# A change to a kernel

A Trainium2 kernel in Tile. Each change is traced through the code before it is run; then its result is given, and at the end why.

## The inputs

From the reference program:

~~~python
D_MODEL = 1024
BATCH = 1
SEQ = 512
DEPTH = 1
GRID_W = 64
CTX_LEN = 256
HEAD_DIM = 64
ROPE_BASE = 10000.0
EPS = 1e-6
BLK = 128
A_HEADS = 8
A_KV_HEADS = 2
WINDOW = 128
SSM_HEADS = 16
SSM_HEADDIM = 64
SSM_INNER = SSM_HEADS * SSM_HEADDIM
SSM_GROUPS = 2
SSM_STATE = 128
SSM_CONV = 3
SSM_CHUNK = 128
SSM_BC = SSM_GROUPS * SSM_STATE
SSM_XBC = SSM_INNER + 2 * SSM_BC
C_HEADS = 8
C_KV_HEADS = 2
D_FF = 2816
FFN_CONV = 3
A_Q_W = A_HEADS * HEAD_DIM
A_KV_W = A_KV_HEADS * HEAD_DIM
C_Q_W = C_HEADS * HEAD_DIM
C_KV_W = C_KV_HEADS * HEAD_DIM
IN_WIDTH = (A_Q_W + 2 * A_KV_W) + (SSM_INNER + SSM_XBC + 2 * SSM_HEADS) + (C_Q_W + 2 * C_KV_W) + 3 * D_MODEL
kernel_name = 'hybrid_swa_ssd_gridattn_convffn_prefix'
_drawn_inputs = setup_inputs
def setup_inputs(seed: int = 0) -> dict:
    key = jax.random.key(seed)
    ks = jax.random.split(key, 32)
    f32 = jnp.float32
    def nrm(k, shape, scale):
        return jax.random.normal(k, shape, f32) * scale
    d = D_MODEL
    dt0 = jnp.exp(jax.random.uniform(ks[11], (DEPTH, 2, SSM_HEADS), f32, math.log(1e-3), math.log(1e-1)))
    return {
        'x': nrm(ks[0], (BATCH, SEQ, d), 1.0),
        'c': nrm(ks[1], (BATCH, d), 1.0),
        'ctx': nrm(ks[2], (BATCH, CTX_LEN, d), 1.0),
        'c_ctx': nrm(ks[3], (d,), 1.0),
        'w_mod': nrm(ks[4], (DEPTH, d, 6 * d), 0.5 * d ** -0.5),
        'b_mod': nrm(ks[5], (DEPTH, 6 * d), 0.02),
        'norm1': 1.0 + nrm(ks[6], (DEPTH, d), 0.05),
        'norm2': 1.0 + nrm(ks[7], (DEPTH, d), 0.05),
        'w_in': nrm(ks[8], (DEPTH, d, IN_WIDTH), d ** -0.5),
        'a_sink': nrm(ks[9], (DEPTH, A_HEADS), 0.5),
        'ssm_conv_w': nrm(ks[10], (DEPTH, SSM_CONV, SSM_XBC), SSM_CONV ** -0.5),
        'ssm_conv_b': nrm(ks[12], (DEPTH, SSM_XBC), 0.02),
        'ssm_A_log': jnp.log(jax.random.uniform(ks[13], (DEPTH, 2, SSM_HEADS), f32, 1.0, 16.0)),
        'ssm_dt_bias': dt0 + jnp.log(-jnp.expm1(-dt0)),
        'ssm_D': 1.0 + nrm(ks[14], (DEPTH, SSM_HEADS), 0.1),
        'ssm_norm': 1.0 + nrm(ks[15], (DEPTH, SSM_INNER), 0.05),
        'c_q_norm': 1.0 + nrm(ks[16], (DEPTH, HEAD_DIM), 0.05),
        'c_k_norm': 1.0 + nrm(ks[17], (DEPTH, HEAD_DIM), 0.05),
        'w_oa': nrm(ks[18], (DEPTH, A_Q_W, d), A_Q_W ** -0.5),
        'w_ob': nrm(ks[19], (DEPTH, SSM_INNER, d), SSM_INNER ** -0.5),
        'w_oc': nrm(ks[20], (DEPTH, C_Q_W, d), C_Q_W ** -0.5),
        'w_out': nrm(ks[21], (DEPTH, d, d), d ** -0.5),
        'ffn_w_up': nrm(ks[22], (DEPTH, d, D_FF), d ** -0.5),
        'ffn_w_gate': nrm(ks[23], (DEPTH, d, D_FF), d ** -0.5),
        'ffn_conv_w': nrm(ks[24], (DEPTH, FFN_CONV, D_FF), FFN_CONV ** -0.5),
        'ffn_conv_b': nrm(ks[25], (DEPTH, D_FF), 0.02),
        'ffn_w_down': nrm(ks[26], (DEPTH, D_FF, d), D_FF ** -0.5),
        'final_norm': 1.0 + nrm(ks[27], (d,), 0.05),
    }
def setup_inputs(seed=0):
    import zlib
    import numpy as np
    out = dict(_drawn_inputs(seed))
    spreads = {}
    factors = {'ctx': 3.911,
     'norm1': 4.273,
     'norm2': 3.5,
     'a_sink': 8.0,
     'ssm_conv_b': 8.0,
     'ssm_D': 200.0,
     'ssm_norm': 6.69,
     'c_q_norm': 8.0,
     'c_k_norm': 8.0,
     'ffn_conv_b': 8.0}
    for name, (base, spread) in spreads.items():
        noise = np.random.default_rng([zlib.crc32(name.encode()), seed]).standard_normal(out[name].shape)
        drawn = base * np.exp(spread * noise) if base else spread * noise
        out[name] = jnp.asarray(drawn.astype(out[name].dtype))
    for name, factor in factors.items():
        out[name] = (out[name] * factor).astype(out[name].dtype)
    return out
~~~

## The kernel

This version passes the check below. Parts that the changes do not touch are left out, as marked.

~~~python
import heapq
from bisect import insort as _insort
import numpy as np
import concourse.bass as bass
import concourse.tile as tile
from concourse import mybir
F32 = mybir.dt.float32
F32R = mybir.dt.float32r
AF = mybir.ActivationFunctionType
ALU = mybir.AluOpType
AX = mybir.AxisListType
PSUM = bass.MemoryType.PSUM
DRAM = bass.MemoryType.DRAM
EPS = 1e-6
NEG = -1.0e30
_COLS = {}
_n = 0
for _name, _w in (("cc", 16), ("norm1", 8), ("norm2", 8), ("ssmn", 8), ("bm1", 16), ("bm2", 16),
                  ("xw", 36), ("xb", 12), ("fw", 66), ("fb", 22), ("sel", 2), ("mhalf", 12)):
    _COLS[_name] = (_n, _n + _w)
    _n += _w
NCOLS = _n
_ROWS = {}
# ... lines 24 to 27 left out
NROWS = _n
_MATS = ["ident", "U", "Lo", "SL", "SU", "ones", "mL", "mR"]
KINDS = list(range(12))
def insort(lst, item):
    _insort(lst, item, key=lambda x: x[0])
class _View:
    def __init__(self, t, ops, sh, lo, hi, dtype):
        self.t, self.ops, self.sh, self.lo, self.hi, self.dtype = t, ops, sh, lo, hi, dtype
    @property
    def shape(self):
        return [self.hi - self.lo] + list(self.sh.shape)
    def _then(self, op, sh, lo=None, hi=None, dtype=None):
        return _View(self.t, self.ops + [op], sh, self.lo if lo is None else lo, self.hi if hi is None else hi, dtype or self.dtype)
    def __getitem__(self, key):
        key = key if isinstance(key, tuple) else (key,)
        if self.t.dram:
            return self._then(("get", key), self.sh)
        lo, hi, _ = key[0].indices(self.hi - self.lo)
        return self._then(("get", key), self.sh[key[1:]], self.lo + lo, self.lo + hi)
    def bitcast(self, dt):
        return self._then(("call", "bitcast", (dt,), {}), self.sh, dtype=dt)
    def unsqueeze(self, d):
        return self._then(("call", "unsqueeze", (d,), {}), np.expand_dims(self.sh, d - 1))
    def broadcast_to(self, shape):
        return self._then(("call", "broadcast_to", (shape,), {}), np.broadcast_to(self.sh, shape[1:]))
    def rearrange(self, pat, **kw):
        def side(x):
            out, grp = [], None
            for w in x.replace("(", " ( ").replace(")", " ) ").split():
                if w == "(":
                    grp = []
                elif w == ")":
                    out.append(grp)
                    grp = None
                elif grp is None:
                    out.append([w])
                else:
                    grp.append(w)
            return out[1:]
        if self.t.dram:
            return self._then(("call", "rearrange", (pat,), kw), self.sh)
        l, r = (side(x) for x in pat.split("->"))
        size = dict(kw)
        for n, grp in zip(self.sh.shape, l):
            known = int(np.prod([size[w] for w in grp if w in size]))
            for w in grp:
                if w not in size:
                    size[w] = n // known
        flat = [w for grp in l for w in grp]
        sh = self.sh.reshape([size[w] for w in flat]).transpose([flat.index(w) for grp in r for w in grp])
        sh = sh.reshape([int(np.prod([size[w] for w in grp])) for grp in r])
        return self._then(("call", "rearrange", (pat,), kw), sh)
    def real(self):
        v = self.t.got
        for op in self.ops:
            v = v[op[1]] if op[0] == "get" else getattr(v, op[1])(*op[2], **op[3])
        return v
    def span(self):
        return self.lo, self.hi, int(self.sh.min()), int(self.sh.max())
class _Tile:
    def __init__(self, pool, shape, dt, tag, bufs, name):
        self.pool, self.shape, self.dt, self.tag, self.bufs, self.name = pool, shape, dt, tag, bufs, name
        self.got, self.ops, self.left = None, [], 0
        self.log = []
        self.dram = pool.kw.get("space") == DRAM
    def make(self):
        self.got = self.pool.got.tile(self.shape, self.dt, tag=self.tag, name=self.name, bufs=self.bufs)
class _Pool:
    def __init__(self, kw, cost):
        self.kw, self.got, self.cm, self.tiles = kw, None, None, []
        self.open = self.close = None
class _Op:
    __slots__ = ("eng", "fn", "dur", "key", "deps", "users", "need", "tiles", "first", "ready", "start", "end", "lat", "got", "what")
class Plan:
    def __init__(self, tc):
        self.tc, self.nc = tc, tc.nc
        self.ops, self.prio, self.side, self.lane, self.n = [], 0, 0, "", 0
        self.queue, self.hold = {}, set()
        self.pools, self.lastpool = [], None
        nc = tc.nc
        self.act, self.dve, self.gps, self.pe, self.sp = (_Eng(self, e, n) for e, n in (
            (nc.scalar, "act"), (nc.vector, "dve"), (nc.gpsimd, "pool"), (nc.tensor, "pe"), (nc.sync, "dma")))
    def op(self, eng, fn, dur, reads, writes, lat=0.0, rmw=False):
        o = _Op()
        o.eng, o.fn, o.dur, o.key, o.lat = eng, fn, dur, (self.prio if eng == "pe" else self.side, len(self.ops)), lat
        o.deps, o.users, o.tiles, o.ready, o.start, o.end = set(self.hold), [], set(), 0.0, None, None
        for views, wr in ((reads, False), (writes, True)):
            for v in views:
                t = v.t
                o.tiles.add(t)
                dram = t.dram
                a, b, c, d = v.span()
                if t.pool.kw.get("space") == PSUM:
                    a, b, c, d = 0, 128, c // 512 * 512, d // 512 * 512 + 511
                keep = []
                for (q, w, s) in t.log:
                    hit = s[0] < b and a < s[1] and s[2] <= d and c <= s[3]
                    if dram:
                        hit = w and not wr
                    if hit and (wr or w):
                        o.deps.add(q)
                    if not (hit and wr and not dram and a <= s[0] and s[1] <= b and c <= s[2] and s[3] <= d):
                        keep.append((q, w, s))
                keep.append((o, wr, (a, b, c, d)))
                t.log = keep
        o.deps.discard(o)
        for t in o.tiles:
            o.deps.add(t.pool.open)
            if not t.ops:
                t.q.append(t)
            t.ops.append(o)
        self.ops.append(o)
        return o
    def pool(self, **kw):
        p = _Pool(kw, None)
        def enter():
            p.cm = self.tc.tile_pool(**kw)
            p.got = p.cm.__enter__()
        p.open = self.op("none", enter, 0.0, [], [])
        if self.lastpool:
            p.open.deps.add(self.lastpool)
        self.lastpool = p.open
        return p
    def shut(self, p):
        o = self.op("none", lambda: p.cm.__exit__(None, None, None), 0.0, [], [])
        for t in p.tiles:
            o.deps.update(t.ops)
        o.deps.add(self.lastpool)
        self.lastpool = o
    def tile(self, p, shape, dt, tag, bufs, lane=None):
        self.n += 1
        lane = self.lane if lane is None else lane
        t = _Tile(p, list(shape), dt, tag, p.kw["bufs"] if bufs is None else bufs, f"{tag}_{self.n}")
        p.tiles.append(t)
        t.q = self.queue.setdefault((id(p), tag, lane), [])
        t.lane = (id(p), tag, lane)
        t.cap = CAPS.get((tag, lane), 99)
        t.grp = (id(p), tag) if (tag, lane) in HOLD else None
        return _View(t, [], np.arange(int(np.prod(shape[1:]))).reshape(shape[1:]) if not t.dram else np.zeros(1, int), 0, shape[0], dt)
    def run(self):
        for o in self.ops:
            o.need = len(o.deps)
            for d in o.deps:
                d.users.append(o)
        for o in self.ops:
            for t in o.tiles:
                t.left += 1
        ready = {e: [] for e in ("act", "dve", "pool", "pe", "dma", "none")}
        free = {e: 0.0 for e in ready}
        used = {}
        order, ev, now, seq = [], [], 0.0, 0
        for o in self.ops:
            if o.need == 0:
                insort(ready[o.eng], (o.key, o))
        while True:
            moved = True
            while moved:
                moved = False
                for e in ready:
                    if not ready[e] or free[e] > now + 1e-9:
                        continue
                    blocked = set()
                    for i, (_, o) in enumerate(ready[e]):
                        fresh = [t for t in o.tiles if t.left > 0 and t.got is None]
                        tags = {}
                        for t in fresh:
                            tags.setdefault((id(t.pool), t.tag), []).append(t)
                        ok = True
                        for g, ts_ in tags.items():
                            if g in blocked or used.get(g, 0) + len(ts_) > ts_[0].bufs:
                                ok = False
                                blocked.add(g)
                            elif any(t not in t.q[:len(ts_)] or used.get(t.lane, 0) >= t.cap or (t.grp and used.get((t.grp, "H"), 0) >= 3) for t in ts_):
                                ok = False
                        if not ok:
                            continue
                        for g, ts_ in tags.items():
                            used[g] = used.get(g, 0) + len(ts_)
                            for t in ts_:
                                t.got = True
                                t.q.remove(t)
                                used[t.lane] = used.get(t.lane, 0) + 1
                                if t.grp:
                                    used[t.grp, "H"] = used.get((t.grp, "H"), 0) + 1
                        del ready[e][i]
                        o.start = now
                        free[e] = now + o.dur
                        o.end = now + o.dur + o.lat
                        seq += 1
                        heapq.heappush(ev, (o.end, seq, 0, o))
                        if o.lat:
                            heapq.heappush(ev, (free[e], seq, 2, None))
                        order.append(o)
                        moved = True
                        break
            if not ev:
                break
            now = ev[0][0]
            while ev and ev[0][0] <= now + 1e-9:
                _, _, kind, o = heapq.heappop(ev)
                if kind == 0:
                    for t in o.tiles:
                        t.left -= 1
                        if t.left == 0:
                            used[(id(t.pool), t.tag)] -= 1
                            used[t.lane] -= 1
                            if t.grp:
                                used[t.grp, "H"] -= 1
                    for u in o.users:
                        u.need -= 1
                        hop = HOP.get((o.eng, u.eng), 0.0)
                        u.ready = max(u.ready, now + hop)
                        if u.need == 0:
                            if u.ready <= now + 1e-9:
                                insort(ready[u.eng], (u.key, u))
                            else:
                                seq += 1
                                heapq.heappush(ev, (u.ready, seq, 1, u))
                elif kind == 1:
                    insort(ready[o.eng], (o.key, o))
        if len(order) != len(self.ops):
            held = {}
            for o in self.ops:
                for t in o.tiles:
                    if t.got and t.left:
                        held.setdefault(t.tag, set()).add((t.lane[2], t.name, t.left, tuple(x.key for x in t.ops if x.end is None)[:3]))
            stuck = [(e, o.key, [(t.tag, t.lane[2]) for t in o.tiles if not t.got]) for e, r in ready.items() for _, o in r[:6]]
            raise RuntimeError(f"the plan stops at {len(order)} of {len(self.ops)} at {now}:\n" + "\n".join(map(str, stuck)) + "\n" + "\n".join(
                f"{k}: {v}" for k, v in held.items() if k in {x[0] for q in stuck for x in q[2]}))
        for o in self.ops:
            for t in o.tiles:
                t.got = None
        for o in order:
            for t in sorted(o.tiles, key=lambda t: t.name):
                if t.got is None:
                    t.make()
            o.got = o.fn()
        self.length = now
HOP = {("dve", "dve"): 0.127, ("act", "act"): 0.13, ("pool", "pool"): 0.1, ("pe", "act"): 0.2, ("pe", "dve"): 0.2, ("act", "pe"): 0.27, ("dve", "pe"): 0.26, ("act", "dve"): 0.142, ("dve", "act"): 0.128,
       ("dve", "pool"): 0.155, ("pool", "dve"): 0.07, ("pool", "act"): 0.08, ("dma", "act"): 0.0, ("dma", "dve"): 0.0, ("dma", "pool"): 0.0,
       ("dma", "pe"): 0.0, ("act", "dma"): 1.24, ("dve", "dma"): 1.22}
CAPS = {("b", k): v for k, v in (("pv", 1), ("tp", 2), ("pg", 2), ("pt", 1), ("fg", 2), ("ft", 1), ("chain", 3), ("mod", 1), ("merge", 3), ("yb", 1), ("dt", 1))}
CAPS["raw", "mod"] = 1
HOLD = {("b", k) for k in ("pv", "pg", "fg", "dt", "mod")}
_RATE = {"act": (0.833, 55.0), "dve": (1.042, 69.0), "pool": (1.9, 70.0)}
class _Eng:
    def __init__(self, plan, real, name):
        self._p, self._r, self._n = plan, real, name
    def __getattr__(self, m):
        def call(*args, **kw):
            vs = [a for a in args if isinstance(a, _View)]
            out = args[0] if args else kw["out"]
            writes = [out] if isinstance(out, _View) else []
            reads = [a for a in args[1:] if isinstance(a, _View)]
            for k, v in kw.items():
                if isinstance(v, _View):
                    (writes if k == "accum_out" else reads).append(v)
            n = max(int(np.prod(a.shape[1:])) for a in vs)
            lat = 0.0
            if self._n == "pe":
                n = int(np.prod(out.shape[1:]))
                if m == "transpose" or args[1].dtype == F32:
                    dur = 107.0 if m == "transpose" else max(400.0, n * 1.667)
                else:
                    dur = max(100.0, n * 0.4205)
                if not kw.get("start", True):
                    reads.append(out)
            elif self._n == "dma":
                side = out if isinstance(out, _View) else args[1]
                other = args[1] if side is out else out
                n = int(np.prod(side.shape if not (isinstance(side, _View) and side.t.dram) else other.shape))
                dur, lat = n * 4 / 360.0, 2200.0
            else:
                rate, fix = _RATE[self._n]
                if self._n == "dve" and m in ("tensor_scalar", "tensor_copy") and not any(a.t.pool.kw.get("space") == PSUM for a in vs):
                    rate = 0.53
                if self._n == "act":
                    fix += 93.0 * sum(isinstance(v, _View) for v in kw.values())
                if self._n == "dve" and m in ("tensor_scalar", "scalar_tensor_tensor"):
                    fix += 62.0 * sum(isinstance(v, _View) for v in args[2:4 if m == "tensor_scalar" else 3])
                if self._n == "pool" and kw.get("op") == ALU.pow:
                    rate, fix = 165.0, 300.0
                if m == "reciprocal":
                    rate = 8.3
                if self._n == "pool" and m == "tensor_scalar":
                    rate = 3.7
                dur = fix + rate * n
            f = getattr(self._r, m)
            res = lambda a: a.real() if isinstance(a, _View) else a
            def fn():
                return f(*[res(a) for a in args], **{k: res(v) for k, v in kw.items()})
            o = self._p.op(self._n, fn, dur / 1e3, reads, writes, lat / 1e3)
            o.what = (m, n)
            return o
        return call
def emit(tc, A, dbg=None):
    P = Plan(tc)
    act, dve, pool, pe, sync = P.act, P.dve, P.gps, P.pe, P.sp
    def T(pl, shape, dt=F32, tag=None, bufs=None, lane=None):
        return P.tile(pl, shape, dt, tag, bufs, lane)
    def DBG(name, ap):
        if dbg is not None and name in dbg:
            sync.dma_start(dbg[name], ap if ap.dtype == F32 else ap.bitcast(F32))
    def split(hi, lo, src, he=None, le=None):
        if he is None or he is act:
            act.activation(hi, src, AF.Copy)
        else:
            he.tensor_copy(hi, src)
        (le or dve).tensor_tensor(lo, src, hi.bitcast(F32), op=ALU.subtract)
    opened = {}
    def openp(name, **kw):
        opened[name] = P.pool(name=name, **kw)
        return opened[name]
    def closep(name):
        P.shut(opened.pop(name))
    def ph(n, lane="", side=None):
        P.prio, P.lane, P.side = n, lane, n if side is None else side
    cst = openp("cst", bufs=1, side="left")
    wp = openp("wp", bufs=3, side="left")
    fil = openp("fil", bufs=5, side="left")
    hp = openp("hp", bufs=1, side="left")
    yp = openp("yp", bufs=1, side="right")
    hcp = openp("hcp", bufs=1, side="right")
    psb = openp("psb", bufs=4, space=PSUM)
    psS = openp("psS", bufs=2, space=PSUM)
    dr = openp("dr", bufs=1, space=DRAM)
    def bank(shape=(128, 512), lane=None):
        return T(psb, list(shape), F32, "b", lane=lane)
    def S2(shape=(128, 1024)):
        return T(psS, list(shape), F32, "S")
    def ftile(shape=(128, 512), dt=F32):
        return T(fil, list(shape), dt, "f")
    def wchunk(src, le=None):
        raw = T(wp, [128, 1024], F32, "raw", bufs=3)
        sync.dma_start(raw, src)
        hi = T(wp, [128, 1024], F32R, "whi")
        lo = T(wp, [128, 1024], F32R, "wlo")
        split(hi, lo, raw, le=le)
        return hi, lo
    cols = T(cst, [128, NCOLS], F32, "cols")
    sync.dma_start(cols, A["cols"])
    mats = T(cst, [128, len(_MATS), 128], F32, "mats")
    sync.dma_start(mats, A["mats"])
    rows = T(cst, [128, NROWS], F32, "rows")
    cs = T(cst, [128, 2, 4, 64], F32, "cs")
    def col(name, i=None, j=None):
        a, b = _COLS[name]
        if i is None:
            return cols[:, a:b]
        return cols[:, a + i:a + (i + 1 if j is None else j)]
    def row(name):
        a, b = _ROWS[name]
        return rows[:, a:b]
    M = {n: mats[:, i, :] for i, n in enumerate(_MATS)}
    ident = M["ident"]
    def rstd(out, ss, n, scale):
        dve.tensor_scalar(out, ss, scale, EPS, op0=ALU.mult, op1=ALU.add)
        pool.tensor_tensor(out, out, col("mhalf", 0, n), op=ALU.pow)
    p0 = openp("p0", bufs=1, side="left")
    sch = T(p0, [128, 16], F32, "sch")
    dve.tensor_scalar(sch, col("cc"), 0.5, None, op0=ALU.mult)
    sct = T(p0, [128, 16], F32, "sct")
    act.activation(sct, sch, AF.Tanh)
    sc = T(cst, [128, 16], F32, "sc")
    dve.scalar_tensor_tensor(sc, sct, 1.0, sch, op0=ALU.add, op1=ALU.mult)
    cp = T(p0, [128, 8, 4], F32R, "cp")
    scv = sc.rearrange("p (v k) -> p k v", v=2)
    act.activation(cp[:, :, 0:4:2], scv, AF.Copy)
    dve.tensor_tensor(cp[:, :, 1:4:2], scv, cp[:, :, 0:4:2].bitcast(F32), op=ALU.subtract)
    xs = []
    ss = T(p0, [128, 6], F32, "ss")
    rs = T(p0, [128, 6], F32, "rs")
    for b in range(6):
        xt = T(p0, [128, 1024], F32, "x", bufs=6)
        sync.dma_start(xt, A["x"][b * 128:(b + 1) * 128] if b < 4 else A["ctx"][(b - 4) * 128:(b - 3) * 128])
        xs.append(xt)
    sync.dma_start(rows, A["rows"])
    sync.dma_start(cs, A["cs"])
    for b in range(6):
        jk = T(p0, [128, 1024], F32, "jk")
        act.activation(jk, xs[b], AF.Square, accum_out=ss[:, b:b + 1])
        if b == 3:
            rstd(rs[:, 0:4], ss[:, 0:4], 4, 1.0 / 1024)
        if b == 5:
            rstd(rs[:, 4:6], ss[:, 4:6], 2, 1.0 / 1024)
    for b in range(6):
        dve.tensor_scalar(xs[b], xs[b], rs[:, b:b + 1], None, op0=ALU.mult)
    pc = S2((128, 16, 2))
    for n in range(4):
        pr = bank((128, 512))
        for kp in range(4):
            whi, wlo = wchunk(A["w_m1"][n * 4 + kp])
            for j in range(2):
                k = kp * 2 + j
                for w in (whi, wlo):
                    pe.matmul(pr[0:4], cp[:, k], w[:, j * 512:(j + 1) * 512], start=(k == 0 and w is whi), stop=(k == 7 and w is wlo))
        rw = T(p0, [4, 512], F32, "rw")
        act.activation(rw, pr[0:4], AF.Copy)
        for j in range(4):
            pe.matmul(pc[:, n * 4 + j], rw[:, j * 128:(j + 1) * 128], col("sel")[0:4], start=True, stop=True)
    md = T(p0, [128, 16, 2], F32, "md")
    dve.tensor_tensor(md, pc, col("bm1").unsqueeze(2).broadcast_to([128, 16, 2]), op=ALU.add)
    a1 = T(p0, [128, 8, 2], F32, "a1")
    dve.scalar_tensor_tensor(a1, md[:, 8:16], 1.0, col("norm1").unsqueeze(2).broadcast_to([128, 8, 2]), op0=ALU.add, op1=ALU.mult)
    xT = T(p0, [128, 8, 768], F32, "xT")
    for k in range(8):
        p = bank()
        for b in range(4):
            pe.transpose(p[:, b * 128:(b + 1) * 128], xs[b][:, k * 128:(k + 1) * 128], ident)
        act.activation(xT[:, k, 0:512], p, AF.Copy)
        p = bank((128, 256))
        for b in range(2):
            pe.transpose(p[:, b * 128:(b + 1) * 128], xs[4 + b][:, k * 128:(k + 1) * 128], ident)
        act.activation(xT[:, k, 512:768], p, AF.Copy)
    hh = T(hp, [128, 8, 512], F32R, "hh")
    hl = T(hp, [128, 8, 512], F32R, "hl")
    ch = T(hcp, [128, 8, 256], F32R, "ch")
    cl = T(hcp, [128, 8, 256], F32R, "cl")
    for k in range(8):
        for v, o, w, dh, dl in ((0, 0, 512, hh, hl), (1, 512, 256, ch, cl)):
            t = xT[:, k, o:o + w]
            dve.tensor_scalar(t, t, a1[:, k, v:v + 1], md[:, k, v:v + 1], op0=ALU.mult, op1=ALU.add)
            split(dh[:, k], dl[:, k], t)
    DBG("hT", xT)
    closep("p0")
    def tok(tb, k):
        if tb < 4:
            return hh[:, k, tb * 128:(tb + 1) * 128], hl[:, k, tb * 128:(tb + 1) * 128]
        return ch[:, k, (tb - 4) * 128:(tb - 3) * 128], cl[:, k, (tb - 4) * 128:(tb - 3) * 128]
    def mm3(out, sh, sl, mh, ml, start, stop):
        pe.matmul(out, sh, mh, start=start, stop=False)
        pe.matmul(out, sh, ml, start=False, stop=False)
        pe.matmul(out, sl, mh, start=False, stop=stop)
    def gemm_fm(out, ws, mh, ml, n0, n1, start=True, stop=True):
        nk = len(ws)
        for k, (sh, sl) in enumerate(ws):
            mm3(out, sh, sl, mh[:, k, n0:n1], ml[:, k, n0:n1], start and k == 0, stop and k == nk - 1)
    def wk(c, nk=8, off=0):
        return [(c[0][:, off + k * 128:off + (k + 1) * 128], c[1][:, off + k * 128:off + (k + 1) * 128]) for k in range(nk)]
    def gemm_tm(out, chs, tb, width, per):
        for k in range(8):
            c = chs[k // per]
            o = (k % per) * width
            sh, sl = tok(tb, k)
            mm3(out, sh, sl, c[0][:, o:o + width], c[1][:, o:o + width], k == 0, k == 7)
    att = openp("att", bufs=1, side="left")
    def bc(ap, dim, shape):
        return ap.unsqueeze(dim).broadcast_to(shape)
# ... lines 476 to 480 left out
    def rope(dst, src, br, qk, tb, nh):
        n = 2 * nh * 64
        t = [T(att, [128, 512], F32, f"t{i}")[:, 0:n] for i in (1, 2)]
        v4 = lambda x: x.rearrange("p (a h d) -> p a h d", a=2, h=nh)
        for j in range(2):
            tb2 = tabs[:, qk, j, tb:tb + 2] if br == 0 else cs[:, j, tb:tb + 2]
            dve.tensor_tensor(v4(t[j]), v4(src), bc(tb2, 2, [128, 2, nh, 64]), op=ALU.mult)
        d, t1, t2 = (x.rearrange("p (h e d) -> p h e d", e=2, d=32) for x in (dst, t[0], t[1]))
        dve.tensor_tensor(d[:, :, 0], t1[:, :, 0], t2[:, :, 1], op=ALU.subtract)
        dve.tensor_tensor(d[:, :, 1], t1[:, :, 1], t2[:, :, 0], op=ALU.add)
    def headnorm(src, nh2, n):
        sq = T(att, [128, 512], F32, "t1")[:, 0:n]
        act.activation(sq, src, AF.Square)
        s = T(att, [128, 16], F32, "hs", bufs=2)
        dve.reduce_sum(s[:, 0:nh2], sq.rearrange("p (h d) -> p h d", d=64), axis=AX.X)
        rstd(s[:, 0:nh2], s[:, 0:nh2], nh2, 1.0 / 64)
        o = src
        dve.tensor_tensor(o.rearrange("p (h d) -> p h d", d=64), src.rearrange("p (h d) -> p h d", d=64), bc(s[:, 0:nh2], 2, [128, nh2, 64]), op=ALU.mult)
        return o
    def kv_proj(br):
        chs = [wchunk(A["w_kv"][br * 2 + i], pool) for i in range(2)]
        V = T(att, [128, 6, 2, 128], F32R, "V")
# ... lines 503 to 558 left out
    def att_unit(br, u, V, kT, qT, y32):
        for hd in range(4):
            head = u * 4 + hd
            a, b = (slice(0, 64), slice(64, 128)) if hd % 2 == 0 else (slice(64, 128), slice(0, 64))
            for q0 in (0, 2):
                pts = []
                for qb in (q0, q0 + 1):
                    S = S2()
# ... lines 567 to 600 left out
                for gi, kts in enumerate(groups):
# ... lines 602 to 612 left out
                    for j, kt in enumerate(kts):
                        for w, pw in enumerate((phi, plo)):
                            last = pe.matmul(pv[:, c0:c1], V[:, kt, u], pw[:, j, c0:c1], start=(gi == 0 and j == 0 and w == 0), stop=(gi == 2 and j == n - 1 and w == 1))
                tm = T(att, [128, 256], F32, "tm")
                act.activation(tm[a], pv[b], AF.Copy)
                dve.tensor_tensor(y32[a, head // 2, q0 * 128:(q0 + 2) * 128], pv[a], tm[a], op=ALU.add)
            if head == 6:
                mark.append(last)
    xsc = T(dr, [6, 128, 1024], F32, "xsc")
    bsc = T(dr, [6, 128, 256], F32, "bsc")
# ... lines 623 to 625 left out
    def halves(name, n):
        t = T(cst, [128, n], F32, name + "h")
        dve.tensor_scalar(t, col(name), 0.5, None, op0=ALU.mult)
        return t
    xwh, xbh = halves("xw", 36), halves("xb", 12)
    def conv_silu(out, p, w, b, acc):
        n = p.shape[-1]
        act.activation(acc, p, AF.Identity, bias=b, scale=w[1])
        dve.scalar_tensor_tensor(acc[:, 1:n], p[:, 0:n - 1], w[0], acc[:, 1:n], op0=ALU.mult, op1=ALU.add)
        dve.scalar_tensor_tensor(acc[:, 0:n - 1], p[:, 1:n], w[2], acc[:, 0:n - 1], op0=ALU.mult, op1=ALU.add)
        act.activation(out, acc, AF.Tanh)
        dve.scalar_tensor_tensor(out, out, 1.0, acc, op0=ALU.add, op1=ALU.mult)
# ... lines 638 to 726 left out
    def z_part():
        for n in range(4):
            chs = [wchunk(A["w_z"][n * 2 + i], pool) for i in range(2)]
            for pr in range(2):
                p = bank((128, 2, 256), lane="fg")
                for t in range(2):
                    gemm_tm(p[:, t], chs, pr * 2 + t, 256, 4)
                th = ftile((128, 2, 256))
                act.activation(th, p, AF.Tanh, scale=0.5)
                dve.scalar_tensor_tensor(th, th, 1.0, p, op0=ALU.add, op1=ALU.mult)
                sync.dma_start(zsc[pr * 2:pr * 2 + 2, :, n * 256:(n + 1) * 256].rearrange("t p c -> p t c"), th)
# ... lines 738 to 806 left out
    def v864(t):
        return t.rearrange("p (h d) -> p h d", d=64)
    for g in range(2):
# ... lines 810 to 820 left out
        H = [None, None]
        seen = set()
        for i in range(6):
            for d in range(2):
                c = orders[d][i]
                hs = slice(d * 16 + g * 8, d * 16 + g * 8 + 8)
                if c < 4:
# ... lines 828 to 833 left out
                    eb = bc(eac[:, c, hs], 2, [128, 8, 64])
                    if c not in seen:
                        dve.tensor_tensor(ya, v864(py), eb, op=ALU.mult)
                        seen.add(c)
# ... lines 838 to 865 left out
    def scan_g(g):
# ... lines 867 to 876 left out
        for c in range(4):
# ... lines 878 to 889 left out
            for q in range(2):
# ... lines 891 to 897 left out
                E = T(ss2, [128, 4, 128], F32, "E")
                act.activation(E, pseg, AF.Exp)
                W = T(ss2, [128, 4, 128], F32, "W")
# ... lines 901 to 921 left out
    def merge(br, gi, w, yt, first, nrm=None):
        wc = None
        for m in range(8):
# ... lines 925 to 928 left out
            p = bank()
            if nrm is None:
                if m % 2 == 0:
                    wc = wchunk(A[w][m // 2])
# ... lines 933 to 939 left out
            else:
                t = ftile()
                dve.scalar_tensor_tensor(t, tg, 1.0, p, op0=ALU.add, op1=ALU.mult)
                if nrm is not None:
                    dve.tensor_tensor(t, t, nrm, op=ALU.mult)
                (pool if nrm is None else dve).tensor_tensor(m32[:, m], m32[:, m], t, op=ALU.add)
            if nrm is not None:
                split(mT[0][:, m], mT[1][:, m], m32[:, m])
    for g in range(2):
# ... lines 949 to 1002 left out
    def wo_done(tb, n, p):
        sl = slice(n * 512, (n + 1) * 512)
        t = ftile()
        dve.tensor_tensor(t, p, g1[:, sl], op=ALU.mult)
        dve.tensor_tensor(x2[:, tb, sl], x2[:, tb, sl], t, op=ALU.add)
# ... lines 1008 to 1070 left out
    r3 = T(cst, [128, 4], F32, "r3")
    def down_mm(p, tb, c, fs, first, last):
        for i, f in enumerate(fs):
            mm3(p, ah[:, f, tb * 128:(tb + 1) * 128], al[:, f, tb * 128:(tb + 1) * 128], c[0][:, i * 512:(i + 1) * 512], c[1][:, i * 512:(i + 1) * 512], first and i == 0, last and i == len(fs) - 1)
    def down_done(tb, n, p):
        sl = slice(n * 512, (n + 1) * 512)
        t = ftile()
        dve.tensor_tensor(t, p, g2[:, sl], op=ALU.mult)
        dve.tensor_tensor(x2[:, tb, sl], x2[:, tb, sl], t, op=ALU.add)
        jk = ftile()
        act.activation(jk, x2[:, tb, sl], AF.Square, accum_out=s3[:, tb, n:n + 1])
# ... lines 1082 to 1105 left out
def lay_out(x, c, ctx, c_ctx, w_mod, b_mod, norm1, norm2, w_in, a_sink, ssm_conv_w, ssm_conv_b, ssm_A_log, ssm_dt_bias,
# ... lines 1107 to 1110 left out
    def fm(w):
        K, N = w.shape
        return ctgs(w.reshape(K // 128, 128, N // 128, 128).transpose(2, 1, 0, 3)).reshape(N // 128, 128, K)
    def tm(w, width):
        K, N = w.shape
        kk = 1024 // width
        v = w.reshape(K // 128 // kk, kk, 128, N // width, width).transpose(3, 0, 2, 1, 4)
        return ctgs(v).reshape(-1, 128, 1024)
    W = np.asarray(w_in)[0]
    perm = np.concatenate([np.arange(0, 64, 2), np.arange(1, 64, 2)])
    def heads(w):
        K, N = w.shape
        return w.reshape(K, N // 64, 64)[:, :, perm].reshape(K, N)
# ... lines 1124 to 1127 left out
    A = {}
# ... lines 1129 to 1151 left out
    def put(name, v):
        a, b = _COLS[name]
        cols[:v.shape[0], a:b] = v
# ... lines 1155 to 1173 left out
    A["cs"] = ctgs(np.tile(np.stack([np.cos(ang), np.sin(ang)]).astype(f32), 2).reshape(2, 4, 128, 64).transpose(2, 0, 1, 3))
# ... lines 1175 to 1181 left out
def kernel(**inputs):
    import concourse.bacc as _bacc
    from concourse.bass_utils import run_bass_kernel_spmd as _run
    A = lay_out(**{k: np.asarray(v) for k, v in inputs.items()})
    nc = _bacc.Bacc("TRN2", target_bir_lowering=False, num_devices=1)
    arrays, args = {}, {}
    for name, a in A.items():
        arrays[f"in_{name}"] = a
        args[name] = nc.dram_tensor(f"in_{name}", a.shape, mybir.dt.from_np(a.dtype), kind="ExternalInput").ap()
    args["out"] = nc.dram_tensor("out_0", (512, 1024), F32, kind="ExternalOutput").ap()
# ... lines 1192 to 1196 left out
~~~

## The check

Each version is built for the chip and then run in the instruction-level simulator with its race detector on. The run must end, and the outputs must be finite and agree with the reference within bounds. A version can fail by a data race, a semaphore race, a deadlock, NaN or inf, wrong values, a read of memory that it has not written, or a refusal by the build. The simulator fills memory that was never written with NaN and refuses most reads of bytes that still belong to an earlier tile. Tile gives a tile its slot at its first write; tiles of one tag take their slots in the order in which the code first writes them, while other ready work may be reordered; a deadlock over slots is found when the kernel is built. The race detector takes semaphore waits and drains, with what follows from them, as order. Queue order serves between TensorE's matmuls and transposes, except in the row-tile case below; on another engine it does not order a compute instruction's write after an earlier compute instruction's read, whatever the distance. It also counts as data races, when nothing orders them, two engines on one PSUM bank and 32-partition quadrant, reads included; two matmuls from different row tiles of one tiling mode into one bank and quadrant; and two Pool instructions in which different Q7 cores both read or both write the same 16 partitions, the cores being counted from each operand's start partition. A wait on an engine's compute instruction covers its earlier compute instructions. Most reads of SBUF or PSUM bytes last written under another tensor's name are refused, padding included.

## Change 1, to the kernel above

~~~diff
--- before.py
+++ after.py
@@ -257,11 +257,17 @@
         for o in self.ops:
             for t in o.tiles:
                 t.got = None
+        last = {}
         for o in order:
             for t in sorted(o.tiles, key=lambda t: t.name):
                 if t.got is None:
                     t.make()
             o.got = o.fn()
+            if o.eng != "none":
+                q = last.get(o.eng)
+                if q is not None:
+                    self.tc.add_manual_dep(o.got.ins, q.got.ins.name, mybir.DependencyInfo(mybir.DependencyClass.NoSync, mybir.DependencyReason.DATA), reason="order")
+                last[o.eng] = o
         self.length = now
 HOP = {("dve", "dve"): 0.127, ("act", "act"): 0.13, ("pool", "pool"): 0.1, ("pe", "act"): 0.2, ("pe", "dve"): 0.2, ("act", "pe"): 0.27, ("dve", "pe"): 0.26, ("act", "dve"): 0.142, ("dve", "act"): 0.128,
        ("dve", "pool"): 0.155, ("pool", "dve"): 0.07, ("pool", "act"): 0.08, ("dma", "act"): 0.0, ("dma", "dve"): 0.0, ("dma", "pool"): 0.0,
~~~

### Trace

1. The diff has one hunk with two additions, both in the emission part of `Plan.run`. `last = {}` is a Python dict keyed by engine name. Inside `for o in order`, after `o.got = o.fn()`, each op whose `o.eng` is not `"none"` gets `add_manual_dep(o.got.ins, q.got.ins.name, ... NoSync, DATA ...)` towards the previous op of the same engine. No tile, tag, bank, shape, index or semaphore is named.

2. Does the name `last` collide with anything? `run` uses `ready, free, used, order, ev, now, seq, held, stuck`. `last` in `att_unit` and in `down_mm` are locals of other functions. `self.lastpool` is an attribute. The name is free.

3. Does `o.got` hold an instruction? `_Eng.call` defines `fn` as `return f(*[...], **{...})`, so it returns what the builder returns. `_Op.__slots__` contains `"got"`. Pool ops return None, or the value of `__exit__`, but they carry `"none"` and are skipped by `if o.eng != "none"`. The printed engine methods are `activation`, `tensor_tensor`, `tensor_scalar`, `scalar_tensor_tensor`, `reduce_sum`, `matmul`, `transpose`, `dma_start` and `tensor_copy`. The passing code keeps a result of its own kind in `mark.append(last)`, where `last` is the `_Op` and not the instruction; whoever reads `mark` is left out. Whether each returned object has `.ins` is not printed, but the documented form of the call is `tc.add_manual_dep(from_inst, to_inst.name, mybir.DependencyInfo(mybir.DependencyClass.NoSync, mybir.DependencyReason.DATA), reason="...")`, and the diff matches it argument by argument.

4. Which way does the edge point? `from_inst` is `o.got.ins`, the later op, and the name is that of `q`, the earlier. If `from_inst` is the dependent, the edge says that o follows q. `issue_after(ins)` adds an edge "to `ins` from each instruction the block traces", so "from" is the later instruction and "to" the one waited for. The direction agrees with program order. The reverse reading would contradict tile dependences at once, but that wording closes it.

5. First trips: on `dma`, `sync.dma_start(cols, ...)` finds `q` None, so `last["dma"]` is set. The second, `mats`, gets an edge to `cols`. On `dve`, `sch` is first and the next op in `order` is linked to it. A middle trip links, for example, one matmul of a `gemm_fm` to the matmul before it in `order`. On the last trip the output store is linked to the store before it. Each engine becomes one chain in emission order.

6. Can the chains form a cycle with data dependences? Every edge goes from a later emitted op to an earlier one. Tile's RAW, WAR and WAW edges also go from later trace to earlier. All therefore agree with the single linear order `order`, which is acyclic.

7. Can slots make a cycle? Tile releases a slot after all accessors of the tile; a new tile of the tag takes its slot at its first write. `make()` runs at the first op that touches the tile, in `order`. The plan simulates slots: `used.get(g, 0) + len(ts_) > ts_[0].bufs` refuses a start, and `used[...] -= 1` occurs only when `t.left == 0` at an op's end event. So at each first use in `order`, either a slot of that tag is still unused or some older tile of that tag has every accessor already earlier in `order`. Take `"b"` with 4 bufs: a fifth bank starts only after all ops of one earlier bank have ended. With program order enforced per engine, the first unissued op in `order` always has its predecessors done and a free slot. No deadlock follows.

8. Does a tile's first op write it? If its first op were a read, the slot order would differ, but `t.make()` order and first-write order coincide for the printed tiles, such as `raw`, `whi` and `pr`. The pool ops with `cm.__exit__` wait through `o.deps.update(t.ops)`, so pool closing is also in line.

9. Does NoSync drop a needed wait? The edges are added and none is replaced by the diff. A risk arises where a pair already has a real dependence: consecutive `dve.tensor_scalar(t, ...)` then the subtract of `split` on one tile need a semaphore, since the Trainium skill says the VectorE drain does not make a same-engine read-after-write safe. Could a NoSync/DATA entry overwrite the Sync one for the same name? Consecutive same-engine pairs with real RAW are common here, for instance `t` into `d[:, :, 0]` in `rope`. Tile tracks dependences by access history, and the call "records an edge"; nothing printed says that it replaces one. The documented use is ordering on top of dependences, so the suspicion remains a builder question and not a finding.

10. Do DMA chains matter? All DMAs issue from `nc.sync`; NoSync adds issue order only, and completion waits stay with Tile's semaphores. The `xsc` and `zsc` DRAM reads after writes keep Tile's own edges.

11. Are new operands or memory involved? None: SBUF, PSUM and DRAM contents and sizes are unchanged.

12. Forecast: the change pins per-engine order to an order already proven feasible by the plan's slot model. The riskiest addition is the NoSync edge beside a true same-engine dependence; the documented role of `add_manual_dep` as a recorded extra edge closes it as far as the text goes. A pass is expected.

Verdict before the run: it passes the check (chance of passing: 77 in 100).

### Result

The version passed the check.

## Why change 1 passed

A near version deadlocked:

~~~text
DeadlockException: Deadlock detected!
  line 1198, in kernel: with tile.TileContext(nc) as tc:
~~~

From that version to this one:

~~~diff
--- before.py
+++ after.py
@@ -267,5 +267,5 @@
                 q = last.get(o.eng)
                 if q is not None:
-                    self.tc.add_manual_dep(q.got.ins, o.got.ins.name, mybir.DependencyInfo(mybir.DependencyClass.NoSync, mybir.DependencyReason.DATA), reason="order")
+                    self.tc.add_manual_dep(o.got.ins, q.got.ins.name, mybir.DependencyInfo(mybir.DependencyClass.NoSync, mybir.DependencyReason.DATA), reason="order")
                 last[o.eng] = o
         self.length = now
~~~

The place where this could most easily have broken is the direction of the new edge. `self.tc.add_manual_dep(o.got.ins, q.got.ins.name, ...)` passes the later op `o` first and the earlier op `q`, taken from `last[o.eng]`, by name. The two runs fix the meaning: the first argument is the instruction that waits, the name is the one waited for. So each engine's ops form a chain along `order`, the same way as the data edges that Tile draws from later to earlier instructions, and the graph has no cycle.

The near version differs only in that line: `add_manual_dep(q.got.ins, o.got.ins.name, ...)`. There every op waits for its successor on the same engine. Where a later op of the engine depends on an earlier one, as `dve.scalar_tensor_tensor(sc, sct, 1.0, sch, ...)` does on the op that writes `sch`, the reversed edges between them close a cycle, whether or not the two are neighbours in `order`. The message, `DeadlockException: Deadlock detected!` inside `with tile.TileContext(nc) as tc:`, comes from the build and names no pair; such a cycle is the likely one.

Slots stay safe because `Plan.run` starts an op only if `used.get(g, 0) + len(ts_) > ts_[0].bufs` is false, and lowers `used` only when a tile's last op has ended, so `order` is feasible under the chain. The deciding rule comes from the code and the two runs.

The trace in hindsight. The forecast was right. Step 4 decided it, with step 6 for the cycle and step 7 for slots. It inferred the direction from `issue_after`, which does not state argument order; the near version's run now confirms it.

Step 8 is loose: "the printed tiles, such as `raw`, `whi` and `pr`" covers only some tiles, and much of the kernel is left out. Step 3 left open whether every returned object has `.ins`; the pass settles that for every op the kernel emits. Step 9 left open whether a NoSync entry replaces a real dependence; the check found no race or wrong value, which settles it for this build under the simulator only; a chip run is not run.

To carry over. When manual ordering edges are added to a Tile kernel, check which argument is the waiting instruction and that every edge runs the same way as the data dependences, then that the enforced order is feasible for the tile slots.
